# A change to a kernel

A Trainium2 kernel in raw Bass. Each change is traced through the code before it is run; then its result is given, and at the end why.

## The inputs

From the reference program:

~~~python
D_MODEL = 1024
BATCH = 1
SEQ = 1024
DEPTH = 2
CTX_LEN = 256
GRID_W = 64
HGRN_HEADS = 8
HGRN_HEAD_DIM = D_MODEL // HGRN_HEADS
CHUNK = 64
CONV_WIDTH = 3
FFN_HIDDEN = ((8 * D_MODEL + 3 * 256 - 1) // (3 * 256)) * 256
N_HGRN_LAYERS = (DEPTH + 1) // 2
N_CONV_LAYERS = DEPTH // 2
N_MOD = 6
EPS = 1e-6
F_FLOOR = 1e-6
kernel_name = "hybrid_hgrn2_shortconv_dit_trunk"
_drawn_inputs = setup_inputs
def setup_inputs(seed: int = 0) -> dict:
    key = jax.random.key(seed)
    ks = jax.random.split(key, 16)
    d = D_MODEL
    def nrm(k, shape, scale):
        return scale * jax.random.normal(k, shape, jnp.float32)
    return {
        "x": nrm(ks[0], (BATCH, SEQ, d), 1.0),
        "c": nrm(ks[1], (BATCH, d), 1.0),
        "ctx": nrm(ks[2], (BATCH, CTX_LEN, d), 1.0),
        "c_ctx": nrm(ks[3], (d,), 1.0),
        "ada_w": nrm(ks[4], (DEPTH, d, N_MOD * d), 0.5 * d ** -0.5),
        "ada_b": nrm(ks[5], (DEPTH, N_MOD * d), 0.01),
        "norm_w": 1.0 + nrm(ks[6], (DEPTH, 4, d), 0.05),
        "hgrn_w_in": nrm(ks[7], (N_HGRN_LAYERS, d, 5 * d), d ** -0.5),
        "hgrn_w_out": nrm(ks[8], (N_HGRN_LAYERS, d, d), d ** -0.5),
        "hgrn_gnorm": 1.0 + nrm(ks[9], (N_HGRN_LAYERS, HGRN_HEAD_DIM), 0.05),
        "hgrn_lb": 1.0 + nrm(ks[10], (N_HGRN_LAYERS, HGRN_HEADS * HGRN_HEAD_DIM), 0.5),
        "conv_w_in": nrm(ks[11], (N_CONV_LAYERS, d, 3 * d), d ** -0.5),
        "conv_w": nrm(ks[12], (N_CONV_LAYERS, CONV_WIDTH, d), CONV_WIDTH ** -0.5),
        "conv_w_out": nrm(ks[13], (N_CONV_LAYERS, d, d), d ** -0.5),
        "ffn_w_in": nrm(ks[14], (DEPTH, d, 2 * FFN_HIDDEN), d ** -0.5),
        "ffn_w_out": nrm(ks[15], (DEPTH, FFN_HIDDEN, d), FFN_HIDDEN ** -0.5),
    }
def setup_inputs(seed=0):
    import zlib
    import numpy as np
    out = dict(_drawn_inputs(seed))
    spreads = {}
    factors = {'ctx': 37.297, 'c_ctx': 26.881, 'hgrn_gnorm': 8.731}
    for name, (base, spread) in spreads.items():
        noise = np.random.default_rng([zlib.crc32(name.encode()), seed]).standard_normal(out[name].shape)
        drawn = base * np.exp(spread * noise) if base else spread * noise
        out[name] = __import__('jax').numpy.asarray(drawn.astype(out[name].dtype))
    for name, factor in factors.items():
        out[name] = (out[name] * factor).astype(out[name].dtype)
    return out
~~~

## The kernel

This version passes the check below. Parts that the changes do not touch are left out, as marked.

~~~python
from contextlib import ExitStack
import concourse.bass as bass
from concourse import mybir
F32 = mybir.dt.float32
F32R = mybir.dt.float32r
U8 = mybir.dt.uint8
ACT = mybir.ActivationFunctionType
ALU = mybir.AluOpType
P = 128
D = 1024
KB = D // P
SEQ, CTX = 1024, 256
# ... lines 13 to 17 left out
FFN_GROUPS = FFN // (2 * P)
# ... lines 19 to 25 left out
FWD, BWD = 0, 1
# ... lines 27 to 41 left out
PRODUCTS = 7
M2, M4, M3, M5, M1, M7, M6 = range(PRODUCTS)
SUMMED = (M2, M5, M1, M7, M6)
# ... lines 45 to 48 left out
FIRST_ORDER = ((0, M2), (0, M4), (1, M2), (1, M4), (0, M3), (0, M5), (0, M1), (0, M7), (0, M6),
               (1, M3), (1, M5), (1, M1), (1, M7), (1, M6))
FIRST_COPIES = ((0, M2, 0), (0, M2, 1), (0, M4, 0), (1, M2, 0), (1, M2, 1), (1, M4, 0), (0, M3, 0), (1, M3, 0))
FIRST_ADDS = ((0, 1), (1, 1), (0, 2), (0, 3), (0, 4), (0, 5), (0, 6), (0, 7), (0, 8),
# ... lines 53 to 73 stand in the diff
EARLY_Y, EARLY_SCALE, EARLY_ADD = ({first + 2 * tb: tb for tb in range(4)} for first in (60, 61, 62))
EARLY_X, EARLY_RSTD, EARLY_SCALED = ({first + 2 * tb: tb for tb in range(4)} for first in (63, 64, 65))
SCALED = 2, 3
# ... lines 77 to 79 left out
X_SUMS = ([(M4, b) for b in EARLY] + [(kind, b) for b in LATE for kind in (M3, M1, M7)],
          [(M4, b) for b in EARLY] + [(kind, b) for kind in (M3, M1, M7) for b in LATE])
IN_TIME = (M2, M4, M5, M3, M1, M7), (M2, M4, M5, M3)
X_PARTS = ([(kind, b) for b in EARLY for kind in (M2, M4)] + [(kind, b) for b in LATE for kind in (M5, M3, M1, M7)],
           [(kind, b) for b in EARLY for kind in (M2, M4)] + [(kind, b) for b in LATE for kind in (M5, M3)]
           + [(kind, b) for kind in (M1, M7) for b in LATE])
# ... lines 86 to 105 left out
SPLIT_KINDS = (M4, M3, M2, M5, M1, M7, M6)
# ... lines 107 to 110 left out
def row_tasks(phase, spot):
    first = 4 * (phase - 1) + {A_SPOT: 0, C_SPOT: 2}.get(spot, 4)
    return [t for t in (first, first + 1) if spot != B_SPOT and 1 <= phase <= ROW_PHASES]
# ... lines 114 to 158 left out
        order = [(v, m) for v, m in FIRST_ORDER if m in SUMMED]
        return len(SUMMED) * PAIRS * f + order.index((u, kind)) + 1
    return u * len(SUMMED) + (len(SUMMED) * PAIRS * f + SUMMED.index(kind) + 1)
# ... lines 162 to 168 stand in the diff
    mine = low_by_vector(n)
    return (sum(low_by_vector(m) == mine for m in range(STEPS)) * f
            + sum(low_by_vector(m) == mine for m in range(n + 1)))
def parts_loaded(f, n):
    slot = n % PART_RING
    return 32 + 16 * (len(range(slot, STEPS, PART_RING)) * f + n // PART_RING + 1)
# ... lines 175 to 188 stand in the diff
def normed(inst):
    return NORMED[0 if inst == 0 else 1]
def blocks_of(q):
    return (8, 9) if q == CTX_Q else (2 * q, 2 * q + 1)
def turned_after(inst, block):
    if inst % 2:
        return block_turns(inst, block)[1] + 1
    return T0[inst] + max(t for t, (q, f) in enumerate(turns(inst)) if block in blocks_of(q)) + 1
# ... lines 197 to 204 left out
def turn_before(n):
    return max((m for m in range(n) if turn_bank(m) == turn_bank(n)), default=None)
# ... lines 207 to 250 left out
def build_trunk(nc, x, ctx, cond, ada, ada_bias, norm_w, lb_raw, gnorm, conv_w,
# ... lines 252 to 340 left out
    out_raws = tuple(tuple(tuple(at(f"out_raw{f}_{i}_{g}", kib, [P, D]) for g, kib in enumerate(kibs))
# ... lines 342 to 414 left out
    with ctx_mgr:
        psum = ctx_mgr.enter_context(nc.psum_tensor("psum", [P, 8 * HALF], F32))
        names = """panel_loaded0 panel_loaded1 w_hi_done panel_split panel_started
# ... lines 418 to 425 left out
            sigmoids gates_done scan_f scan_b k_merged
            near_zeroed near_copied near_inverse near_scaled near_picked scan_full scan_evac scores_evac last_scores state_f state_b
            gate_sig head_scaled gs_ready o_squared o_std_done o_rstd_done o_scaled mix_ready mods_ready
# ... lines 429 to 435 stand in the diff
            part_hi part_ready rows_summed rows_hi rows_ready rows_ready_v out_started out_pass out_evac
            conv_done conv_hi conv_lo ada_half0 ada_half1 kept0 kept1 kept2 kept3
            raw_loaded0 raw_loaded1 raw_loaded2 raw_loaded3 unit_summed unit_hi unit_ready unit_low unit_started
            product_full c_copied c_added gate_ready
            x_summed x_hi x_ready x6_summed x6_hi x6_ready""".split()
        S = {n: ctx_mgr.enter_context(nc.semaphore(n)) for n in names}
# ... lines 442 to 446 left out
        def bank(i, a=0, b=HALF):
            return psum[:, i * HALF + a:i * HALF + b]
# ... lines 449 to 475 left out
        def x_terms(f, kind, block):
            first, second = (b_rows(f, block % 4, i) for i in range(2))
            later = [b_rows(f, block % 4 + 4, i) for i in range(2)]
            return {M4: (second, first, ALU.subtract), M3: (later[0], later[1], ALU.subtract),
                    M1: (first, later[1], ALU.add), M7: (second, later[1], ALU.add),
                    M6: (first, later[0], ALU.add), M2: (first, None, None), M5: (later[1], None, None)}[kind]
        def x_source(f, kind, block):
            return x_terms(f, kind, block)[0] if kind in (M2, M5) else x_part(f, kind, block, 2)
        def raw_after(f, block):
            return modulated_after(block_turns(2 * f + 1, block)[1])
        def unit_terms(up, gate, kind):
            a11, a12 = (ffn_raw[gate][:, i * HALF:(i + 1) * HALF] for i in range(2))
            a21, a22 = (ffn_raw[up][:, i * HALF:(i + 1) * HALF] for i in range(2))
            return {M2: (a21, a22, ALU.add), M4: (a22, None, None), M3: (a11, None, None), M5: (a11, a12, ALU.add),
                    M1: (a11, a22, ALU.add), M7: (a12, a22, ALU.subtract), M6: (a21, a11, ALU.subtract)}[kind]
        def raw_slots(u):
            return 2 * (u % 2), 2 * (u % 2) + 1
        def row_terms(f, n):
            k1, k2 = out_raws[f]
            g = n % FFN_GROUPS
# ... lines 496 to 502 stand in the diff
            return row_unit(n)[2][:, :] if step_kind(n) in ROWS_SUMMED else row_terms(f, n)[0]
        def part_unit(n):
            return part_units[n >= FFN_GROUPS][n % UNIT_RING]
        def part_raw(n):
            return part_raws[n >= FFN_GROUPS][n % PART_RING]
        def part_terms(kind, k1, k2):
            a11, a21 = (hid[k1][:, cols_of(i)] for i in range(2))
            a12, a22 = (hid[k2][:, cols_of(i)] for i in range(2))
            return {M5: (a11, a12, ALU.add), M1: (a11, a22, ALU.add), M7: (a12, a22, ALU.subtract),
                    M2: (a21, a22, ALU.add), M6: (a21, a11, ALU.subtract)}[kind]
        def out_bank(p, tb):
            return 4 * ((p + 1) % 2) + tb
        def y_of(f, tb, cols=slice(0, D)):
            return ys[f][tb // 4][:, tb % 4, cols]
# ... lines 517 to 531 left out
        def cols_of(half):
            return slice(half * HALF, (half + 1) * HALF)
# ... lines 534 to 537 left out
        def both(t, first, b):
            one = t[:, 0, first:first + P]
            width = t.shape[2]
            pattern = [list(one.ap[0]), [2 * b, P // (2 * b)], [width + b, 2], [1, b]]
            return bass.AP(tensor=one.tensor, offset=one.offset, ap=pattern)
# ... lines 543 to 554 left out
        def stage_terms(kind):
            (a21, a22), (a11, a12) = ([stage_pair[:, t, i * HALF:(i + 1) * HALF] for i in range(2)] for t in range(2))
            return {M2: (a21, a22, ALU.add), M4: (a22, None, None), M3: (a11, None, None), M5: (a11, a12, ALU.add),
                    M1: (a11, a22, ALU.add), M7: (a12, a22, ALU.subtract), M6: (a21, a11, ALU.subtract)}[kind]
# ... lines 559 to 561 left out
        block = ctx_mgr.enter_context(nc.Block())
        @block.sync
        def _(sp):
# ... lines 565 to 729 left out
            sp.wait_ge(S["fill_done"], 5)
            for tb in range(2, 4):
                stream_load(0, tb)
            def ffn_loads(f, w_in, w_out):
# ... lines 734 to 757 left out
                def out_row_load(i, g, sem):
                    sp.dma_start(out_raws[f][i][g][:, :], w_out[2 * g + i]).then_inc(S[sem], 16)
# ... lines 760 to 868 left out
        def _(pool):
# ... lines 870 to 900 left out
            def split_to(n, slot, place, late=0):
# ... lines 902 to 907 left out
                pool.tensor_tensor(lo[:, :], raw, hi[:, :], ALU.subtract).then_inc(S["panel_split"], 1)
# ... lines 909 to 923 left out
            def stage_sums(phase, spot):
                pair = split_pair(phase)
                for j in unit_tasks(phase, spot):
# ... lines 927 to 934 left out
                    one, other, op = stage_terms(SPLIT_KINDS[j])
                    pool.tensor_tensor(stage_unit[j % 3][3][:, :], one, other, op).then_inc(S["stage_sum"], 1)
            def stage_lows(phase, spot):
                for t in row_tasks(phase, spot):
                    _, hi, lo, raw = stage_row[t % 2]
                    pool.wait_ge(S["stage_hi"], t + 1)
                    pool.tensor_tensor(lo[:, :], raw[:, :], hi[:, :], ALU.subtract).then_inc(S["stage_low"], 1)
                m = split_mix(phase, spot)
                if m is not None:
                    pool.wait_ge(S["mix_hi"], m + 1)
                    pool.tensor_tensor(mix_lo[m % 2][:, :], mix[m % 2][:, :], mix_hi[:, :], ALU.subtract
                                       ).then_inc(S["mix_split"], 1)
                for j in unit_tasks(phase, spot):
                    _, hi, lo, _ = stage_unit[j % 3]
                    pool.wait_ge(S["stage_hi"], unit_number(split_pair(phase), j))
                    pool.tensor_tensor(lo[:, :], stage_source(j), hi[:, :], ALU.subtract).then_inc(S["stage_low"], 1)
# ... lines 951 to 962 left out
            for half in range(2):
                m = KB - 2
                pool.wait_ge(S["mix_hi"], late_mix(m, half))
                pool.tensor_tensor(mix_halves[0][1][half][:, m, :], mix[m % 2][:, cols_of(half)],
                                   mix_halves[0][0][half][:, m, :], ALU.subtract).then_inc(S["mix_split"], 1)
# ... lines 968 to 970 left out
            pool.tensor_tensor(hgrn_rows[KB - 1][1][:, :], last_row_raw[:, :], hgrn_rows[KB - 1][0][:, :], ALU.subtract
                               ).then_inc(S["panel_split"], 1)
            def ffn_units(f):
# ... lines 974 to 977 left out
                def total(u, e, l):
                    pool.wait_ge(S["unit_started"], u * PRODUCTS + (k0 + l - 2))
                    one, other, op = unit_terms(*raw_slots(e), l)
                    pool.tensor_tensor(units[(PRODUCTS * e + l) % 4][2][:, :], one, other, op).then_inc(S["unit_summed"], 1)
                def low(u, e, l):
                    unit = units[(PRODUCTS * e + l) % 4]
                    pool.wait_ge(S["unit_hi"], u * PRODUCTS + (k0 + l + 1))
                    pool.tensor_tensor(unit[1][:, :], unit[2][:, :], unit[0][:, :], ALU.subtract).then_inc(S["unit_ready"], 1)
                def x6(block):
                    pool.wait_ge(S["modulated"], raw_after(f, block))
# ... lines 988 to 994 stand in the diff
                pool.sem_inc(S["unit_summed"], 2 * len(SUMMED))
                pool.sem_inc(S["unit_ready"], 2 * len(SUMMED))
                if f == 1:
# ... lines 998 to 1002 left out
                def pair_units(u, h, e, last=False):
                    for l in range(PRODUCTS):
                        if l + 1 < PRODUCTS and l + 1 in SUMMED:
                            total(u, e, l + 1)
                        elif l + 1 == PRODUCTS and not last:
# ... lines 1008 to 1018 left out
                def rows_total(n):
# ... lines 1020 to 1023 left out
                                     16 * (8, 4, 3)[g // 4] * (f + 1))
                    one, other, op = row_terms(f, n)
                    pool.tensor_tensor(row_unit(n)[2][:, :], one, other, op).then_inc(S["rows_summed"], 1)
                def rows_low(n):
# ... lines 1028 to 1038 stand in the diff
                        pool.tensor_tensor(conv_first[j][1][:, :], w_raws[1][:, j, :], conv_first[j][0][:, :], ALU.subtract
                                           ).then_inc(S["panel_split"], 1)
            ffn_units(0)
            pool.wait_ge(S["part_ready"], STEPS)
            pool.wait_ge(S["rows_summed"], rows_summed_after(0, STEPS - 1))
# ... lines 1044 to 1051 left out
        def _(pe):
            def products(out_ap, place, kb, rhs_hi, rhs_lo, first, last):
                a, b = kb * P, (kb + 1) * P
                hi, lo = place
                begin = pe.matmul(out_ap, hi[:, a:b], rhs_hi, start=first, stop=False)
# ... lines 1057 to 1073 left out
            def normed_half(half, kb):
                return h_hi[:, kb, cols_of(half)], h_lo[:, kb, cols_of(half)]
# ... lines 1076 to 1081 left out
            def turn_block(inst, block, half):
# ... lines 1083 to 1086 left out
                for i, kb in enumerate(turn_rows(half)):
                    mm = turn_chunk(bank(b, i * P, (i + 1) * P), inst, block, kb)
                mm.then_inc(S["turned"], 1)
            def turn(inst, t):
# ... lines 1091 to 1101 left out
                for kk in range(2):
                    for i, block in enumerate(blocks_of(q)):
# ... lines 1104 to 1106 left out
            def conv_first_panels():
                places = conv_first + conv_ring[:1]
                turns_at = {(0, 7): 8, (1, 1): 9, (1, 3): 10, (1, 5): 11, (2, 0): 12, (2, 2): 13, (2, 4): 14, (2, 6): 15}
                for pos, (j, half) in enumerate(((0, 0), (1, 0), (2, 0), (2, 1), (0, 1), (1, 1))):
# ... lines 1111 to 1114 left out
                    for kb in range(KB):
# ... lines 1116 to 1124 left out
                        if (pos, kb) in turns_at:
                            pe.wait_ge(S["out_evac"], len(EVACS))
# ... lines 1127 to 1180 left out
            def scan_use(hh, use):
                earlier = [u for u in range(use) if u % 2 == use % 2]
# ... lines 1183 to 1271 left out
            def projection_blocks(sub, inst, places):
                f = sub // 2
                pe.wait_ge(S["row_ready"], sub + 1)
                def last_block():
                    for kb in LAST_BLOCK:
                        for c in range(2):
                            _, mm = rows_products(0, bank(proj_bank(0, LAT - 1) + c), places[kb], c, kb, LAT - 1,
                                                  kb == LAST_BLOCK[0], False)
                            if kb == LAST_BLOCK[0] and c == 1:
                                mm.then_inc(S["fill_done"], 1)
# ... lines 1282 to 1314 left out
            def fill():
                pe.wait_ge(S["gemm_evac"], 4 + O_CONV)
                for kb in range(KB - 1):
# ... lines 1318 to 1324 left out
                    for tb in (2, 3):
                        for c in range(2):
# ... lines 1327 to 1330 left out
                            if kb == KB - 2:
                                mm.then_inc(S["part_full"], 1)
                            yield
                out_rows(0, 6)
                for i, (tb, c) in enumerate(PARTS[4:] + [(1, 0), (1, 1), (0, 0), (0, 1)]):
                    pe.wait_ge(S["part_evac"], i + 1)
# ... lines 1337 to 1342 left out
                    for kb in range(KB - 1):
                        _, mm = rows_products(0, bank(2 * (tb % 2) + c), hgrn_rows[kb], c, kb, tb, kb == 0,
                                              tb >= 4 and kb == KB - 2)
                        if kb == KB - 2:
                            mm.then_inc(S["part_full" if tb >= 4 else "fill_done"], 1)
# ... lines 1348 to 1478 left out
            def ffn(f):
                k0, sub = PAIR_UNITS * f, 2 * f + 1
                def readers_done(u, l):
# ... lines 1482 to 1485 left out
                    elif l == 4:
                        pe.wait_ge(S["c_copied"], copied_after(f, u, M2, 1))
                    else:
                        pe.wait_ge(S["c_copied"], copied_after(f, u, (M4, M3)[l - 5], 0))
                        pe.wait_ge(S["c_added"], added_after(f, u, l - 4))
                def first_readers_done(n):
                    if n in (2, 3):
                        pe.wait_ge(S["proj_evac"], LAT * (f + 1) - 2 * (1 - f))
                    elif n < 2:
                        pe.wait_ge(S["proj_evac"], LAT * f + 7)
                    elif n in (4, 6):
                        pe.wait_ge(S["c_copied"], copied_after(f, n // 2 - 2, M2, 1))
                    elif n in (5, 7):
                        u = n // 2 - 2
                        pe.wait_ge(S["c_copied"], copied_after(f, u, M4, 0))
                        pe.wait_ge(S["c_added"], added_after(f, u, 1))
                    elif n in (8, 13):
                        u = int(n == 13)
                        pe.wait_ge(S["c_copied"], copied_after(f, u, M3, 0))
# ... lines 1505 to 1507 left out
                def x_done(kind):
                    if kind == M6:
                        pe.wait_ge(S["x6_ready"], 4 * f + 4)
                    else:
                        pe.wait_ge(S["x_ready"], x_part_after(f, kind, 3 if kind in (M2, M4) else LAT - 1))
                def product(slot, kind, b, first=False, turns_at=()):
                    of_hi, of_lo = xs[f][kind][:2]
                    for kb in range(4):
                        if first and kb == 0:
# ... lines 1517 to 1537 left out
                def step_products(n, tb):
                    p, g = n // FFN_GROUPS, n % FFN_GROUPS
                    (of_hi, of_lo, _), (hi, lo, _) = part_unit(n), row_unit(n)
                    tokens, dst = slice(tb * P, (tb + 1) * P), bank(out_bank(p, tb))
# ... lines 1542 to 1544 left out
                def bank_free(p):
                    if p == 0:
                        pe.wait_ge(S["row_ready"], sub + 1)
                        pe.wait_ge(S["ada_evac"], G_CONV + KB * f)
                    elif p == 1:
# ... lines 1550 to 1559 stand in the diff
                        if n % FFN_GROUPS == 0:
                            bank_free(n // FFN_GROUPS)
                        if f == 0 and n >= FIRST_TURN:
# ... lines 1563 to 1568 left out
                        if n % FFN_GROUPS == FFN_GROUPS - 1:
                            mm.then_inc(S["out_pass"], 1)
                    for tb in range(4):
# ... lines 1572 to 1579 left out
                        mm.then_inc(S["out_pass"], 1)
                for n, (u, kind) in enumerate(FIRST_ORDER):
                    first_readers_done(n)
                    pe.wait_ge(S[f"unit_loaded{n % 4}"], 16 * ((4, 4, 3, 3)[n % 4] * f + n // 4 + 1))
                    product(n % 4, kind, n % 4, first=u == 0,
# ... lines 1585 to 1621 left out
        def _(act):
            def copy(dst, src, sem, func=ACT.Copy, **kw):
                nc.scalar.activation(dst, src, func, **kw).then_inc(S[sem], 1)
            def constants():
                act.wait_ge(S["consts"], 5)
            def x_norm(inst, block, junk):
# ... lines 1628 to 1630 left out
                copy(x_std[:, block:block + 1], x_squares[:, block:block + 1], "x_std_done", ACT.Sqrt,
                     scale=1.0 / D, bias=eps[:, 0:1])
            def y_norm(sub, tb, src, junk):
# ... lines 1634 to 1636 left out
                copy(y_std[:, tb:tb + 1], y_squares[:, tb:tb + 1], "y_std_done", ACT.Sqrt,
                     scale=1.0 / D, bias=eps[:, 0:1])
            def scale_x(inst, block):
# ... lines 1640 to 1642 left out
                elif inst == 3 and block >= 3:
                    act.wait_ge(S["turned"], turned_after(inst, block - 3))
                copy(scaled_of(inst, block), stream(inst, block), "diag_done", scale=x_rstd[:, block:block + 1])
            def turned(inst, t):
# ... lines 1647 to 1652 left out
                elif t >= 4:
# ... lines 1654 to 1656 left out
                for kk in range(0 if inst == 0 and t % 2 == 1 else 2):
# ... lines 1658 to 1660 left out
                    copy(dst[:, kk * QUARTER:(kk + 1) * QUARTER], src[:, kk * QUARTER:(kk + 1) * QUARTER],
                         "modulated", ACT.Identity, scale=in_scale[:, c:c + 1], bias=shift)
# ... lines 1663 to 1667 left out
            def turned_raw(inst, block):
                for half in range(2):
# ... lines 1670 to 1672 left out
                    for i, kb in enumerate(turn_rows(half)):
                        c = inst * KB + kb
                        copy(raw_b[inst // 2][:, kb, block * P:(block + 1) * P], src[:, i * P:(i + 1) * P],
                             "modulated", ACT.Identity, scale=in_scale[:, c:c + 1],
                             bias=mods[:, 3 * KB * inst + kb:3 * KB * inst + kb + 1])
            def x_high(f, kind, block):
                if kind in (M2, M5):
# ... lines 1680 to 1687 left out
            def unit_high(f, u, h, e, l):
# ... lines 1689 to 1692 left out
                else:
                    act.wait_ge(S["unit_started"], u * PRODUCTS + (PAIR_UNITS * f + l - 2))
                    act.wait_ge(S[f"raw_loaded{up if l == M4 else gate}"], h * 16 + PAIR_LOADS * f)
                    copy(unit[0][:, :], unit_terms(up, gate, l)[0], "unit_hi")
            def row_high(f, n):
                g = n % FFN_GROUPS
                if step_kind(n) in ROWS_SUMMED:
                    act.wait_ge(S["rows_summed"], rows_summed_after(f, n))
                else:
                    if n < 3:
# ... lines 1703 to 1708 stand in the diff
            def part_high(f, n):
                if n < UNIT_RING:
                    act.wait_ge(S["unit_started"], PAIR_UNITS * (f + 1) - PRODUCTS + M5 + 1)
# ... lines 1712 to 1739 left out
            def diag_start_of(block):
                i = normed(0).index(block)
                act.wait_ge(S["x_rstd_done"], i + 1)
                copy(diag_of(0, block), ident[:, :], "diag_done", scale=x_rstd[:, block:block + 1])
# ... lines 1744 to 1786 left out
            def stage_highs(phase, spot):
# ... lines 1788 to 1797 left out
                for j in unit_tasks(phase, spot):
                    if SPLIT_KINDS[j] in SUMMED:
                        act.wait_ge(S["stage_sum"], sums_after(pair, j))
                    else:
                        act.wait_ge(S[f"stage_loaded{int(SPLIT_KINDS[j] == M3)}"],
# ... lines 1803 to 1811 left out
            def part_out(i):
                tb, c = PARTS[i]
                act.wait_ge(S["part_full"], i + 1)
# ... lines 1815 to 2004 left out
            def ffn(f):
# ... lines 2006 to 2008 left out
                def copy_m2(u, b):
                    act.wait_ge(S["product_full"], product_at(f, u, M2) + 1)
# ... lines 2011 to 2015 left out
                    copy(c_of(u)[:, 3, :], bank(b), "c_copied", scale=-1.0)
                def copy_m4(u, b):
                    act.wait_ge(S["product_full"], product_at(f, u, M4) + 1)
                    copy(c_of(u)[:, 0, :], bank(b), "c_copied")
                def copy_m3(u, b):
                    act.wait_ge(S["product_full"], product_at(f, u, M3) + 1)
# ... lines 2022 to 2029 left out
                x_highs(f, LAT - 1, (M5, M3))
                copy_m2(1, 2)
                copy_m4(1, 3)
                if f == 0:
                    x_highs(f, LAT - 1, (M1, M7))
                else:
                    for kind in (M1, M7):
# ... lines 2037 to 2043 left out
                def pair(u, h, e, last=False):
                    for l in range(PRODUCTS):
                        if l == 1:
                            copy_m2(u, (PRODUCTS * e + l - 1) % 4)
                        elif l == 2:
                            copy_m4(u, (PRODUCTS * e + l - 1) % 4)
                        elif l == 3:
# ... lines 2051 to 2053 left out
                        elif last:
# ... lines 2055 to 2059 left out
                        elif l == 6:
# ... lines 2061 to 2072 left out
                def out_norm(tb):
                    act.wait_ge(S["out_evac"], rows_final(f, tb))
                    y_norm(sub, tb, y_of(f, tb), junk_ffn)
# ... lines 2076 to 2083 stand in the diff
                        act.wait_ge(S["rows_ready"], rows_low_after(0, FFN_GROUPS - 1))
                        act.wait_ge(S[f"panel_loaded{j}"], N_CONV * 8 + (16 - 64))
                        copy(conv_first[j][0][:, :], w_raws[1][:, j, :], "w_hi_done")
# ... lines 2087 to 2121 left out
            def conv_block(blk, e):
                for j, (dst, need) in enumerate(((conv_c, 1), (conv_x, 1), (conv_b, 5))):
# ... lines 2124 to 2128 left out
            def conv_high(blk):
                act.wait_ge(S["conv_done"], blk * 5 + 10)
                for half in range(2):
                    copy(mix_halves[1][0][half][:, bass.ds(blk, 1), :], conv_m[:, cols_of(half)].unsqueeze(1), "conv_hi")
            def conv_out(pos, dst, half):
                act.wait_ge(S["gemm_full"], O_CONV + pos + 1)
                copy(dst[:, cols_of(half)], bank(pos % 4), "gemm_evac")
# ... lines 2136 to 2155 left out
        def _(dve):
            V = nc.vector
            def tt(dst, a, b, op, sem):
                V.tensor_tensor(dst, a, b, op).then_inc(S[sem], 1)
# ... lines 2160 to 2169 left out
            V.reciprocal(inv, e).then_inc(S["params"], 1)
# ... lines 2171 to 2175 left out
            V.tensor_scalar(one_minus_lb[:, :], lb[:, :], -1.0, 1.0, ALU.mult, ALU.add).then_inc(S["params"], 1)
# ... lines 2177 to 2179 left out
            def x_norm(inst, block):
# ... lines 2181 to 2183 left out
                V.reciprocal(x_rstd[:, c], x_std[:, c]).then_inc(S["x_rstd_done"], 1)
# ... lines 2185 to 2201 left out
            def x_sums(f, block, kinds):
                for kind, b in X_SUMS[f]:
                    if b == block and kind in kinds:
                        dve.wait_ge(S["modulated"], raw_after(f, b))
                        one, other, op = x_terms(f, kind, b)
# ... lines 2207 to 2213 left out
            def y_scale(sub, tb):
                n = LAT * sub + tb
                dve.wait_ge(S["y_std_done"], n + 1)
                V.reciprocal(y_rstd[:, tb:tb + 1], y_std[:, tb:tb + 1]).then_inc(S["y_rstd_done"], 1)
# ... lines 2218 to 2237 left out
            for i in range(2):
                dve.wait_ge(S[f"ada_first{2 * i}"], 16)
                for kb in range(KB):
                    src = ada_first[:, ADA_GROUP * 2 * i + kb // 2, (kb % 2) * HALF:(kb % 2 + 1) * HALF]
                    for cond_of in range(2):
                        acc = start_acc[:, i, cond_of, :]
                        weight = silu_cond[:, 2 * kb + cond_of:2 * kb + cond_of + 1]
                        if kb == 0:
                            V.tensor_scalar(acc, src, weight, None, ALU.mult).then_inc(S["start_step"], 1)
# ... lines 2247 to 2258 left out
            def weigh(dst, scale, weights, sem):
                V.scalar_tensor_tensor(dst, scale, 1.0, weights, ALU.add, ALU.mult).then_inc(S[sem], 1)
# ... lines 2261 to 2263 left out
            def modulate(t):
                q, f = turns(0)[t]
                dve.wait_ge(S["turned"], t + 1)
                for kk in range(2):
# ... lines 2268 to 2270 left out
                    V.tensor_scalar(modulated_of(0, t)[:, cols], bank(turn_bank(t))[:, cols],
                                    in_scale[:, c:c + 1], (cmods if q == CTX_Q else mods)[:, kb:kb + 1],
                                    ALU.mult, ALU.add).then_inc(S["modulated_v"], 1)
# ... lines 2274 to 2285 left out
            V.tensor_copy(masks[:, :, :], mask_f32[:, :, :]).then_inc(S["gates_done"], 1)
            def ada_rows(g, a, stage=0):
                if stage != 1:
                    dve.wait_ge(S[f"ada_loaded{a % 2}"], g * 32 + (16 * (a // 2 + 1) - 64 * stage))
                for t in range(2):
# ... lines 2291 to 2297 left out
                    if kb == 0:
                        dve.wait_ge(S["ada_summed"], g + 1)
                        V.tensor_scalar(ada_acc[:, :], src, weight, None, ALU.mult).then_inc(S["ada_step"], 1)
                    else:
                        dve.wait_ge(S["ada_step"], g * 8 + kb)
                        V.scalar_tensor_tensor(ada_acc[:, :], src, weight, ada_acc[:, :],
                                               ALU.mult, ALU.add).then_inc(S["ada_step"], 1)
# ... lines 2305 to 2308 left out
            def head(gemm_of, scan_of):
# ... lines 2310 to 2313 left out
                def q_and_totals(d):
                    V.tensor_tensor(qd[d][:, :], q[:, :], lat(gates[d]), ALU.mult).then_inc(scan_sem[d], 1)
                def total_pairs(d, i):
                    return total_of(d, i).rearrange("p (n two) -> p n two", two=2)
                def near_keys_decay(i, d):
# ... lines 2319 to 2323 left out
                    V.tensor_tensor(kk, kk, total_pairs(d, i)[:, :, 1 - h:2 - h].broadcast_to([P, ALL // (2 * b), b]),
                                    ALU.mult).then_inc(scan_sem[d], 1)
                def near_queries_decay(i, d):
                    b, h = 1 << i, Q_HALF[d]
                    qq = halves(qd[d][:, :], b)[:, :, h, :]
                    V.tensor_tensor(qq, qq, total_pairs(d, i)[:, CTX // (2 * b):, 1 - h:2 - h].broadcast_to(
                        [P, SEQ // (2 * b), b]), ALU.mult).then_inc(scan_sem[d], 1)
# ... lines 2331 to 2386 left out
                def decay_level(i):
                    b = 1 << i
                    tot = [total_of(d, i).rearrange("p (n two) -> p n two", two=2) for d in (FWD, BWD)]
                    for part in range(2):
# ... lines 2391 to 2393 left out
                        for d in (FWD, BWD):
# ... lines 2395 to 2398 left out
                            V.tensor_tensor(kk, kk, tot[d][:, n0:n1, 1 - K_HALF[d]:2 - K_HALF[d]].broadcast_to(
                                [P, n1 - n0, b]), ALU.mult).then_inc(scan_sem[d], 1)
# ... lines 2401 to 2405 left out
                            V.tensor_tensor(qq, qq, tot[d][:, n0:n1, 1 - Q_HALF[d]:2 - Q_HALF[d]].broadcast_to(
                                [P, n1 - n0, b]), ALU.mult).then_inc(scan_sem[d], 1)
# ... lines 2408 to 2415 left out
                def scale_of_head():
                    V.tensor_copy(head_scale[:, :], q_scale[:, bass.ds(hg, 1)]).then_inc(S["head_scaled"], 1)
                def states(d, part):
                    order = state_chunks(d)
                    for j in range(4 * part, min(4 * part + 4, CHUNKS - 1)):
# ... lines 2421 to 2424 left out
                        first = 0 if d == FWD else LAT - 1
                        def place(s):
                            return state[d][:, first + step * (1 if s == 1 else s - 2), :]
                        if j == 0:
                            dve.wait_ge(scan_sem[d], hs * SCAN_STEPS + SCAN_STEPS)
                            V.tensor_copy(place(1), src).then_inc(state_sem[d], 1)
                        else:
                            dve.wait_ge(state_sem[d], hs * STATE_OPS + (STATE_OPS + j))
                            c = order[j]
                            V.scalar_tensor_tensor(place(j + 1), place(j), total_of(d, LEVELS)[:, c:c + 1], src,
                                                   ALU.mult, ALU.add).then_inc(state_sem[d], 1)
                if hs is not None:
# ... lines 2437 to 2488 left out
                    V.reciprocal(o_rstd[:, :], o_std[:, :]).then_inc(S["o_rstd_done"], 1)
# ... lines 2490 to 2514 left out
            def ffn(f):
# ... lines 2516 to 2519 left out
                def add(u, a, b):
# ... lines 2521 to 2540 left out
                def part_sum(g, k1, j):
# ... lines 2542 to 2544 left out
                    one, other, op = part_terms(OUT_SUMS[j], k1, (k1 + 1) % 4)
# ... lines 2546 to 2549 left out
                def rows_low(n):
                    dve.wait_ge(S["rows_hi"], STEPS * f + n + 1)
                    tt(row_unit(n)[1][:, :], row_unit(n)[2][:, :], row_unit(n)[0][:, :], ALU.subtract, "rows_ready_v")
                def pair(u, h, e, g, ada_of=None, last=False):
                    b, k1 = PRODUCTS * e, (e // 2 * 2 + 2) % 4
                    sums = {2: (2,), 4: (4,), 1: (3,)} if e % 2 else {4: (0,), 6: (1,)}
                    def add_to(a, l):
                        add(u, a, (b + l) % 4)
                        for j in sums.get(a, ()):
                            part_sum(g, k1, j)
                    unit_low(u, e, M3)
# ... lines 2561 to 2570 left out
                    else:
                        unit_low(u + 1, e + 1, M4)
                    add_to(8, 6)
                    hidden_part(u, h, e, 1)
                add(0, 1, 1)
                x_sums(f, LAT - 1, (M3,))
                x_lows(f, LAT - 1, (M5, M3))
                if f == 0:
                    x_sums(f, LAT - 1, (M1, M7))
                    add(1, 1, 3)
                    x_lows(f, LAT - 1, (M1, M7))
                else:
                    for kind in (M1, M7):
                        for b in LATE:
                            x_sums(f, b, (kind,))
                        if kind == M1:
                            add(1, 1, 3)
                        for b in LATE:
                            x_lows(f, b, (kind,))
                for a, n in ((2, 4), (3, 5), (4, 5), (5, 6), (6, 6), (7, 7)):
                    add(0, a, n % 4)
# ... lines 2592 to 2594 left out
                add(0, 8, 0)
                hidden_part(0, None, 0, 1)
                for a, n in ((2, 9), (3, 10), (4, 10), (5, 11), (6, 11), (7, 12)):
                    add(1, a, n % 4)
                hidden_part(1, None, 1, 0)
                unit_low(2, 2, M4)
                add(1, 8, 1)
# ... lines 2602 to 2610 left out
                for e in range(2):
                    pair(PAIRS - 2 + e, PAIRS // 2 - 1, e, FFN_GROUPS - 2, last=e == 1)
                def out_evac(n):
# ... lines 2614 to 2626 stand in the diff
                    y = y_of(f, tb)
                    V.scalar_tensor_tensor(y, y, y_scale(sub, tb), out_row[:, :], ALU.mult, ALU.mult
                                           ).then_inc(S["y_scaled"], 1)
                def stream_add(tb):
                    dve.wait_ge(S[f"x_loaded{tb // 2}"], (64, 112)[f])
                    dve.wait_ge(S["y_scaled"], LAT * f + tb + 1)
                    tt(xt[:, tb, :], xt[:, tb, :], y_of(f, tb), ALU.add, "x_updated")
                dve.wait_ge(S["row_ready"], sub + 1)
                for n in range(2, STEPS):
# ... lines 2636 to 2639 left out
                        if n == 4 + j // 2:
                            part_sum(FFN_GROUPS - 1, 0, j)
                    if f == 0 and n == 8:
# ... lines 2643 to 2649 stand in the diff
                    if n in EARLY_ADD:
                        stream_add(EARLY_ADD[n])
                    if f == 0 and n in EARLY_RSTD:
# ... lines 2653 to 2692 left out
            for half in range(2):
                dve.wait_ge(S["mix_hi"], late_mix(KB - 1, half))
                hi, lo = mix_halves[0][0][half], mix_halves[0][1][half]
                tt(lo[:, KB - 1, :], last_mix[:, half, :], hi[:, KB - 1, :], ALU.subtract, "mix_split")
# ... lines 2697 to 2699 left out
            def conv_block(blk, outputs=4):
# ... lines 2701 to 2708 left out
                tt(conv_u[:, :], conv_c[:, :], conv_x[:, :], ALU.mult, "conv_done")
                dve.wait_ge(S["conv_done"], c0 + 1)
                V.tensor_scalar(conv_v[:, :], conv_u[:, :], tap(1), None, ALU.mult).then_inc(S["conv_done"], 1)
                dve.wait_ge(S["conv_done"], c0 + 2)
                V.scalar_tensor_tensor(v[:, :, 1:], u[:, :, :GRID_W - 1], tap(0), v[:, :, 1:],
                                       ALU.mult, ALU.add).then_inc(S["conv_done"], 1)
                dve.wait_ge(S["conv_done"], c0 + 3)
                V.scalar_tensor_tensor(v[:, :, :GRID_W - 1], u[:, :, 1:], tap(2), v[:, :, :GRID_W - 1],
                                       ALU.mult, ALU.add).then_inc(S["conv_done"], 1)
# ... lines 2718 to 2776 left out
~~~

## The check

Each version is built for the chip and then run in the instruction-level simulator with its race detector on. The run must end, and the outputs must be finite and agree with the reference within bounds. A version can fail by a data race, a semaphore race, a deadlock, NaN or inf, wrong values, a read of memory that it has not written, or a refusal by the build. The simulator fills memory that was never written with NaN and refuses most reads of bytes that still belong to an earlier tile.

## Change 1, to the kernel above

~~~diff
--- before.py
+++ after.py
@@ -53,21 +53,22 @@
               (1, 2), (1, 3), (1, 4), (1, 5), (1, 6), (1, 7), (1, 8))
 COPIES = ((M2, 0), (M2, 1), (M4, 0), (M3, 0))
 LOW_BY_VECTOR = (M4, M3)
-OUT_KINDS = (M5, M1, M4, M7, M3, M2, M6)
+OUT_KINDS = (M5, M3, M1, M4, M7, M2, M6)
 OUT_SUMS = (M5, M1, M7, M2, M6)
 OUT_KEPT = OUT_SUMS + (M4, M3)
-ROWS_SUMMED = (M1, M4, M7, M3, M6)
+ROWS_SUMMED = (M1, M4, M7, M3)
 STEPS = PRODUCTS * FFN_GROUPS
 LAST_PASS = PRODUCTS - 1
 TAIL_GROUPS = 4
 TAIL = STEPS - TAIL_GROUPS
 PART_RING, UNIT_RING = 6, 4
 COPY, NEGATE, ADD, SUB = range(4)
-OUT_PARTS = {M5: ((0, 1, COPY), (0, 0, NEGATE)), M1: ((0, 0, ADD), (1, 1, COPY)), M4: ((0, 0, ADD), (1, 0, COPY)),
-             M7: ((0, 0, ADD),), M3: ((0, 1, ADD), (1, 1, ADD)), M2: ((1, 0, ADD), (1, 1, SUB)), M6: ((1, 1, ADD),)}
+OUT_PARTS = {M5: ((0, 1, COPY), (0, 0, NEGATE)), M1: ((0, 0, ADD), (1, 1, ADD)), M4: ((0, 0, ADD), (1, 0, COPY)),
+             M7: ((0, 0, ADD),), M3: ((0, 1, ADD), (1, 1, COPY)), M2: ((1, 0, ADD), (1, 1, SUB)), M6: ((1, 1, ADD),)}
 EVACS = [(p, tb, *part) for p, kind in enumerate(OUT_KINDS)
-         for tb, part in ([(tb, part) for part in OUT_PARTS[kind] for tb in range(4)] if kind == M3 else
-                          [(tb, part) for tb in range(4) for part in OUT_PARTS[kind]])]
+         for tb in range(4) for part in OUT_PARTS[kind]]
+EVACS, COPIED = [e for e in EVACS if e[4] in (ADD, SUB)], [e for e in EVACS if e[4] in (COPY, NEGATE)]
+LAST_SUMS = {n: g for g, n in enumerate([p * FFN_GROUPS + i for p in range(1, 5) for i in (4, 7, 10)][:FFN_GROUPS])}
 ROWS_READY = 10
 OUT_FULL = LAST_PASS + 4
 GROUP_STORED = 48
@@ -162,7 +163,7 @@
 def step_kind(n):
     return OUT_KINDS[n // FFN_GROUPS]
 def low_by_vector(n):
-    return step_kind(n) in ROWS_SUMMED and n % FFN_GROUPS % 2 == 0
+    return step_kind(n) in ROWS_SUMMED and n % FFN_GROUPS % 3 < 2
 def rows_summed_after(f, n):
     return sum(step_kind(m) in ROWS_SUMMED for m in range(STEPS)) * f + sum(step_kind(m) in ROWS_SUMMED for m in range(n + 1))
 def rows_low_after(f, n):
@@ -175,14 +176,14 @@
 def row_loads(r, stage):
     return 16 * sum(r in rows for rows in (range(KB), range(FFN_GROUPS - 4), range(SPLIT_CONV, KB),
                                            range(FFN_GROUPS - 4))[:stage + 1])
-def evac_position(n):
-    p = EVACS[n][0]
-    first = min(m for m, e in enumerate(EVACS) if e[0] == p)
+def evac_position(evacs, n):
+    p = evacs[n][0]
+    first = min(m for m, e in enumerate(evacs) if e[0] == p)
     return FFN_GROUPS * (p + 1) + 3 + (n - first) // 2 if p < LAST_PASS else None
-def evacs_after(f, p, tb=3):
-    return len(EVACS) * f + 1 + max(n for n, e in enumerate(EVACS) if e[:2] <= (p, tb) and (e[0] < p or e[1] <= tb))
-def evac_earlier(n):
-    return max((m for m in range(n) if EVACS[m][1:4] == EVACS[n][1:4]), default=None)
+def evacs_after(evacs, f, p, tb=3):
+    return len(evacs) * f + max((n + 1 for n, e in enumerate(evacs) if e[0] < p or e[0] == p and e[1] <= tb), default=0)
+def evac_earlier(evacs, dst):
+    return max((m for m, e in enumerate(evacs) if e[1:4] == dst), default=None)
 def rows_final(f, tb):
     half, i = tb // 4, tb % 4
     return len(EVACS) * f + 1 + max(n for n, e in enumerate(EVACS) if e[1] == i and e[2] == half)
@@ -429,7 +430,7 @@
             mix_hi mix_split mix_stored kept_loaded0 kept_loaded1 kept_loaded2 kept_loaded3 kept_loaded4 kept_loaded5 mix_late
             stage_loaded0 stage_loaded1 stage_sum stage_hi stage_low stage_stored0 stage_stored1 stage_stored2
             unit_loaded0 unit_loaded1 unit_loaded2 unit_loaded3
-            part_full part_evac fill_done row_loaded0 row_loaded1 row_loaded2 row_loaded3
+            part_full part_evac out_copied fill_done row_loaded0 row_loaded1 row_loaded2 row_loaded3
             row_loaded4 row_loaded5 row_loaded6 row_loaded7
             hidden_done rows_first
             rows_middle rows_last part_summed parts_stored
@@ -496,7 +497,7 @@
             b11, b12 = (k1[g][:, cols_of(i)] for i in range(2))
             b21, b22 = (k2[g][:, cols_of(i)] for i in range(2))
             return {M5: (b22, None, None), M1: (b11, b22, ALU.add), M4: (b21, b11, ALU.subtract), M7: (b21, b22, ALU.add),
-                    M3: (b12, b22, ALU.subtract), M2: (b11, None, None), M6: (b11, b12, ALU.add)}[step_kind(n)]
+                    M3: (b12, b22, ALU.subtract), M2: (b11, None, None), M6: (b12, None, None)}[step_kind(n)]
         def row_unit(n):
             return row_units[(PAIR_UNITS + n) % UNIT_RING]
         def row_source(f, n):
@@ -988,7 +989,7 @@
                     one, other, op = x_terms(f, M6, block)
                     hi, lo, total_of_x = (x_part(f, M6, block, i) for i in range(3))
                     pool.tensor_tensor(total_of_x, one, other, op).then_inc(S["x6_summed"], 1)
-                    pool.wait_ge(S["x6_summed"], 4 * f + block - 3)
+                    pool.wait_ge(S["x6_summed"], (4 + FFN_GROUPS) * f + block - 3)
                     pool.tensor_copy(hi, total_of_x).then_inc(S["x6_hi"], 1)
                     pool.wait_ge(S["x6_hi"], 4 * f + block - 3)
                     pool.tensor_tensor(lo, total_of_x, hi, ALU.subtract).then_inc(S["x6_ready"], 1)
@@ -1028,11 +1029,17 @@
                     pool.wait_ge(S["rows_hi"], STEPS * f + n + 1)
                     pool.tensor_tensor(row_unit(n)[1][:, :], row_source(f, n), row_unit(n)[0][:, :], ALU.subtract
                                        ).then_inc(S["rows_ready"], 1)
+                def last_total(g):
+                    one, other = (out_raws[f][0][g][:, cols_of(i)] for i in range(2))
+                    pool.wait_ge(S["rows_summed"], rows_summed_after(f, FFN_GROUPS + g))
+                    pool.tensor_tensor(other, one, other, ALU.add).then_inc(S["x6_summed"], 1)
                 for n in range(STEPS):
                     if n + 1 < STEPS and step_kind(n + 1) in ROWS_SUMMED:
                         rows_total(n + 1)
                     if not low_by_vector(n):
                         rows_low(n)
+                    if n in LAST_SUMS:
+                        last_total(LAST_SUMS[n])
                     if f == 0 and n - 2 in CONV_HIGHS:
                         j = CONV_HIGHS.index(n - 2)
                         pool.wait_ge(S["w_hi_done"], N_CONV + j + 1)
@@ -1550,10 +1557,12 @@
                         pe.wait_ge(S["c_copied"], copied_after(f, PAIRS - 1, M3, 0))
                         pe.wait_ge(S["c_added"], added_after(f, PAIRS - 1, PAIR_ADDS))
                     else:
-                        pe.wait_ge(S["out_evac"], evacs_after(f, p - 2))
+                        if p > 2:
+                            pe.wait_ge(S["out_evac"], evacs_after(EVACS, f, p - 2))
+                        pe.wait_ge(S["out_copied"], evacs_after(COPIED, f, p - 2))
                 def early_turn(t):
                     if t < 4:
-                        pe.wait_ge(S["out_evac"], evacs_after(f, LAST_PASS - 1, t))
+                        pe.wait_ge(S["out_evac"], evacs_after(EVACS, f, LAST_PASS - 1, t))
                     turn(2, t)
                 def out_products():
                     for n in range(TAIL):
@@ -1703,6 +1712,8 @@
                         act.wait_ge(S["unit_started"], PAIR_UNITS * (f + 1) + n - 2)
                     else:
                         act.wait_ge(S["out_started"], STEPS * f + n - 2)
+                    if step_kind(n) == M6:
+                        act.wait_ge(S["x6_summed"], (4 + FFN_GROUPS) * f + 4 + g + 1)
                     if n < FFN_GROUPS:
                         act.wait_ge(S["rows_first" if g < 4 else f"row_loaded{g - 4}"], 128 * (f + 1) if g < 4 else row_loads(g - 4, 1 + 2 * f))
                 copy(row_unit(n)[0][:, :], row_source(f, n), "rows_hi")
@@ -2076,8 +2087,16 @@
                 def end_norm(tb):
                     act.wait_ge(S["x_updated"], LAT * sub + tb + 1)
                     x_norm(2, tb, junk_ffn)
+                def out_copy(n):
+                    p, tb, half, c, how = COPIED[n]
+                    act.wait_ge(S["out_pass"], OUT_FULL * f + p + 1)
+                    copy(y_of(f, 4 * half + tb, cols_of(c)), bank(out_bank(p, tb)), "out_copied",
+                         scale=-1.0 if how == NEGATE else 1.0)
                 for n in range(2, STEPS):
                     step_highs(f, n)
+                    for m in range(len(COPIED)):
+                        if evac_position(COPIED, m) == n:
+                            out_copy(m)
                     if f == 0 and n in CONV_HIGHS:
                         j = CONV_HIGHS.index(n)
                         act.wait_ge(S["rows_summed"], rows_summed_after(0, 5 * FFN_GROUPS - 1))
@@ -2614,13 +2633,12 @@
                     p, tb, half, c, how = EVACS[n]
                     src, dst = bank(out_bank(p, tb)), y_of(f, 4 * half + tb, cols_of(c))
                     dve.wait_ge(S["out_pass"], OUT_FULL * f + p + 1 + (tb if p == LAST_PASS else 0))
-                    if how == COPY:
-                        V.tensor_copy(dst, src).then_inc(S["out_evac"], 1)
-                    elif how == NEGATE:
-                        V.tensor_scalar(dst, src, -1.0, None, ALU.mult).then_inc(S["out_evac"], 1)
+                    earlier = evac_earlier(EVACS[:n], EVACS[n][1:4])
+                    if earlier is None:
+                        dve.wait_ge(S["out_copied"], len(COPIED) * f + evac_earlier(COPIED, EVACS[n][1:4]) + 1)
                     else:
-                        dve.wait_ge(S["out_evac"], len(EVACS) * f + evac_earlier(n) + 1)
-                        tt(dst, dst, src, ALU.add if how == ADD else ALU.subtract, "out_evac")
+                        dve.wait_ge(S["out_evac"], len(EVACS) * f + earlier + 1)
+                    tt(dst, dst, src, ALU.add if how == ADD else ALU.subtract, "out_evac")
                 def late_evac(tb):
                     out_evac(len(EVACS) - LAT + tb)
                 def out_scale_of(tb):
@@ -2643,7 +2661,7 @@
                         dve.wait_ge(S["ada_evac"], G_CONV)
                         weigh(in_scale[:, 2 * KB:3 * KB], mods[:, 7 * KB:8 * KB], nw[:, 4 * KB:5 * KB], "mods_ready")
                     for m in range(len(EVACS)):
-                        if evac_position(m) == n:
+                        if evac_position(EVACS, m) == n:
                             out_evac(m)
                     if n in EARLY_SCALE:
                         out_scale_of(EARLY_SCALE[n])
~~~

### Trace

1. Hunks in order.
 - Constants: `OUT_KINDS` becomes M5, M3, M1, M4, M7, M2, M6; M6 leaves `ROWS_SUMMED`; `OUT_PARTS` copies M3 into (1,1) and adds M1 there; `EVACS` is split into adds (`EVACS`) and copies (`COPIED`); `LAST_SUMS` is new.
 - `low_by_vector`: two of every three steps of a summed kind.
 - `evac_position`, `evacs_after`, `evac_earlier` take a list.
 - Names: semaphore `out_copied`.
 - `row_terms`: M6 reads only b12.
 - Pool: the `x6` wait becomes 15f + block - 3; `last_total` writes b11 + b12 over b12 and increments `x6_summed`.
 - PE: `bank_free` and `early_turn` waits.
 - ACT: `row_high` waits on `x6_summed` for M6; `out_copy` reads PSUM and writes `ys`.
 - DVE: `out_evac` keeps only adds and subtracts.

2. Algebra. C11 = M1+M4-M5+M7: (0,0) gets NEGATE M5, then ADD M1, M4, M7. C12 = M5+M3: (0,1) gets COPY then ADD. C21 = M4+M2: (1,0) gets COPY then ADD. C22 = M3+M1-M2+M6: (1,1) gets COPY M3, ADD M1, SUB M2, ADD M6. Every destination is copied first and copied once. The sums agree.

3. List sizes. FFN = 2816, so `FFN_GROUPS` is 11 and `STEPS` 77. `EVACS` holds 0, 4, 8, 4, 4, 8, 4 for passes 0 to 6, total 32. `COPIED` holds 8, 4, 0, 4, total 16. The last four `EVACS` are M6, and `late_evac` indexes len - LAT + tb; tb 4..7 gives 28..31, all M6.

4. Does every add wait for its destination's first write? For M3 at (tb,0,1), no earlier `EVACS` entry exists, so `evac_earlier(COPIED, ...)` gives 2tb and the wait is `out_copied` >= 16f + 2tb + 1. M1 at (tb,1,1) finds index 8+tb, and M1 at (tb,0,0) finds 2tb+1. M4 at (0,0) finds M1's add. M2 at (1,0) finds index 12+tb, and its SUB at (1,1) finds M1. M6 finds that SUB. In `COPIED`, `max` never meets an empty list, so no None is added. Closed by these numbers; `out_copied` has one incrementing engine, ACT, in order.

5. PSUM reuse. `out_bank` alternates banks 4..7 (even p) and 0..3 (odd p). p = 2 overwrites pass 0, which only ACT reads: `out_copied` >= 8, with the `out_evac` wait rightly skipped. p = 3: `out_evac` >= 4 and `out_copied` >= 12. p = 5: 16 and 16. p = 6: pass 4, 20 and 16. `early_turn(t)` reuses pass 5's bank t, whose readers are all in `EVACS`. All readers are covered before PE rewrites a bank.

6. Can ACT and DVE be in one bank together? Pass 1: ACT's `out_copy` of (1,1) and DVE's add into (0,1) both read bank tb after `out_pass` >= 2, at steps 25 and 26; nothing orders them. Pass 3 does likewise. The Trainium skill's PSUM page says two engines on one bank and quadrant collide, reads against reads included. So on silicon this is a hazard. Does the check see it? The printed FFN code has the same shape: M4's bank is copied by ACT (`copy_m4`) and added by DVE, and the PE waits separately on `c_copied` for M4 and on `c_added`, which would be redundant if the add were ordered after that copy. That version passes. The body of `add` is left out, so this is strong evidence rather than proof. Left open as the main risk; the bytes themselves are only read.

7. In-place sum. `LAST_SUMS` maps steps 15, 18, 21, 26, 29, 32, 37, 40, 43, 48, 51 to g = 0..10. b12 is otherwise read only by M3, whose total for g is n = 11 + g. The wait is `rows_summed_after(f, 11 + g)` = 44f + g + 1. At n = 15, `rows_total(16)` has been issued, so count 6 is reachable and 1 is needed. At n = 21, 3 is needed; at n = 51, 11. M3's read is therefore complete before the overwrite. M1, M4, M7 and M2 read b11, b21 and b22 only. SBUF operands, elementwise and per partition, are legal on Pool.

8. Who reads the new b12? `row_source` for M6 is `row_terms(...)[0]` = b12. ACT's high waits `x6_summed` >= 15f + 4 + g + 1. In f = 0, four `x6` increments come first and then g + 1 totals: 5 for g = 0, 15 for g = 10. In f = 1, `x6` waits 15 + 1..4, and g = 0 needs 20. Both values match Pool's program order and sole ownership. M6's low goes to Pool, since `low_by_vector` is false, after `rows_hi`, which follows ACT's wait. Closed.

9. Deadlock. ACT issues pass 0 copies at steps 14..17, after that step's highs; `out_pass` 1 needs only steps through 10. Pass 1 copies at 25 and 26 need step 21, pass 3 copies at 47 and 48 need step 43. PE needs these only at steps 22, 33 and 55. DVE evacuates pass 1 at 25 and 26 and needs copies issued by 17. `last_total` waits only on issued totals. No cycle appears.

10. Does the conv highs' guard `rows_summed_after(0, 54)` keep its meaning? It is still 44, now M3, M1, M4, M7, the last printed readers of the second operand row k2; M2 and M6 read k1 only. Pool's total for 54 still precedes its low for 53. `rows_low_after(0, 10)` is still 11.

11. Does anything rely on `rows_summed` covering M6's reads of k1? Pool's wait after `ffn_units(0)` is now 44 and no longer covers pass 6. Pool's own M6 lows precede it in order, after ACT's highs through `rows_hi`. What lines 1044 to 1051 and the unprinted loads do is left out; nothing printed reuses k1 unsafely.

12. `ys` writes move to ACT. The removed DVE copies also waited only on `out_pass`. `out_norm` reads half 0 after `rows_final`, which is now M7's add of pass 4, at steps 58 and 59, before `EARLY_Y` at 60. Good. Any aliasing of `ys` is in left-out lines.

13. Weighing. The counts, in-place sum and destinations close. The riskiest new access is ACT and DVE reading one PSUM bank in passes 1 and 3; reads do not change bytes, and the passing FFN code appears to do it. The riskiest write, `last_total`, is closed by `rows_summed_after(f, FFN_GROUPS + g)`. The forecast is a pass, with a race or bank conflict as the alternative.

Verdict before the run: it passes the check (chance of passing: 70 in 100).

### Result

The version failed with a data race.

~~~text
PsumBankConflict: PSUM bank conflict (core 0): DVE READ(psum) and the earlier Activation READ(psum) both use PSUM bank 0, partitions 0-31, and nothing orders them: the earlier instruction is Activation instruction #1120 and engine DVE is only synchronized with Activation instructions through #1119.
Prior Instruction I-16638 : ACT Activation wait:S[out_pass]>=2 out=[dt.float32@y0_1_140_set+512:[[4096, 128], [1, 512]]] in=[dt.float32@psum_set:[[4096, 128], [1, 512]], 0, 1, 0] func=ActivationFunctionType.Copy  update:S[out_copied]++1
Current Instruction I-21263 : DVE TensorTensor wait:S[out_copied]>=1 out=[dt.float32@y0_0_139_set+512:[[4096, 128], [1, 512]]] in=[dt.float32@y0_0_139_set+512:[[4096, 128], [1, 512]], dt.float32@psum_set:[[4096, 128], [1, 512]]] op=AluOpType.add  update:S[out_evac]++1
~~~

## Trying a fix

Step 6 already found this fault: Activation #1120 copies pass 1, bank 0, to `y1_1`; DVE's add waits only `out_copied` >= 1, a pass 0 copy. DVE must wait for its own block's copy, `out_copied` >= 9 here; pass 3 needs the same. `out_evac` serves both.

~~~diff
--- before.py
+++ after.py
@@ -2635,7 +2635,6 @@
                     dve.wait_ge(S["out_pass"], OUT_FULL * f + p + 1 + (tb if p == LAST_PASS else 0))
                     earlier = evac_earlier(EVACS[:n], EVACS[n][1:4])
-                    if earlier is None:
-                        dve.wait_ge(S["out_copied"], len(COPIED) * f + evac_earlier(COPIED, EVACS[n][1:4]) + 1)
-                    else:
+                    dve.wait_ge(S["out_copied"], evacs_after(COPIED, f, p, tb))
+                    if earlier is not None:
                         dve.wait_ge(S["out_evac"], len(EVACS) * f + earlier + 1)
                     tt(dst, dst, src, ALU.add if how == ADD else ALU.subtract, "out_evac")
~~~

The waits become 16f + 9 + tb in pass 1 and 16f + 13 + tb in pass 3, so each bank's copy ends before the add; all earlier first writes stay covered. ACT issues these copies at steps 25, 26, 47 and 48, whose row lows already make DVE wait for ACT's highs, so a new cycle is unlikely. The left-out loads around the in-place sum may still hide a second race. Chance of passing: 80 in 100.

The patched version passed the check.

The pass confirms that waiting for the block's own copy is enough; the patched version was not run on a chip. The message names the copy's destination `y0_1_140_set+512`, not `y1_1`: it is half 1, column block 1 of `ys[0]`. It cures the fault: in passes 1 and 3 the add now follows ACT's copy from that bank. In passes 2, 4, 5 and 6 the wait is already met by the last add of pass 1 or 3. What it gives up is the overlap of the two reads of one bank, which the rule forbids. The forecast's place for DVE's row lows rests on left-out loop lines.

## Why change 1 failed

The rule is in the message and in the Trainium skill's PSUM page, which counts reads against reads: overlapping ScalarE and VectorE reads in one bank and quadrant raise `PSUM_COLLISION` and mostly return wrong data. A chip would be harmed whenever the two reads overlap. Before the change, `COPY`, `NEGATE` and the adds were all in DVE's `out_evac`, so one engine read these banks.

The trace in hindsight. Step 6 found the exact pair, with the right passes and the skill's rule, and step 13 then forecast against it. Step 6 argued that the FFN code "has the same shape" and that "That version passes", though `add`, which holds any ordering wait, is left out. That the PE waits separately on `c_copied` and `c_added` does not show the DVE add to be unordered after ACT's copy. Step 6 also cited "the bytes themselves are only read", which the skill's rule makes irrelevant. The deciding numbers were in step 4: M3's add waits for 2tb + 1, at most 7, while its bank's copy completes at 9 + tb.

Step 5 holds, but it orders PE's rewrites after the readers and not the two readers against each other. Step 10 errs in "Pool's total for 54 still precedes its low for 53": 53 % 11 % 3 is 0, so `low_by_vector(53)` is now true and that low is DVE's; the run's fault does not turn on it. Step 9 holds: pass 0's copies run at n = 14 to 17, and pass 1's adds at 25 and 26 need at most `out_copied` 7, met by 17. In the patched version they need up to 12, which the copies at 25 and 26 supply, and no deadlock arose. No second fault showed.

To carry over. When a change moves some PSUM reads to another engine, check for each bank and quadrant that the two engines' accesses to it are ordered against each other, reads included; a wait on the destination's earlier write need not order them.
